# A change to a kernel

A Trainium2 kernel in raw Bass. Each change is traced through the code before it is run; then its result is given, and at the end why.

## The inputs

From the reference program:

~~~python
D_MODEL = 1024
BATCH = 1
SEQ = 512
DEPTH = 2
NORM_EPS = 1e-6
D_FF = 2816
D_MIX = D_MODEL
MLA_HEADS = 8
MLA_NOPE_DIM = 64
MLA_ROPE_DIM = 32
MLA_V_DIM = 64
MLA_QK_DIM = MLA_NOPE_DIM + MLA_ROPE_DIM
MLA_Q_RANK = 256
MLA_KV_RANK = 128
MLA_WIDTH = MLA_HEADS * MLA_V_DIM
ROPE_THETA = 10000.0
Q_BLOCK = 128
CONV_WIDTH = D_MIX // 4
CONV_KERNEL = 31
HY_WIDTH = D_MIX - MLA_WIDTH - CONV_WIDTH
HY_ORDER = 2
HY_SHORT_KERNEL = 3
HY_EMB_DIM = 33
HY_FILTER_DIM = 64
HY_FAST_DECAY_PCT = 0.3
HY_SLOW_DECAY_PCT = 1.5
HY_DECAY_TARGET = 1e-2
HY_FILTER_OUT = HY_ORDER * 2 * HY_WIDTH
IN_MLA_Q = MLA_Q_RANK
IN_MLA_KV = MLA_KV_RANK
IN_MLA_KPE = MLA_ROPE_DIM
IN_CONV = 2 * CONV_WIDTH
IN_HY = (HY_ORDER + 1) * HY_WIDTH
OFF_Q = 0
OFF_KV = OFF_Q + IN_MLA_Q
OFF_KPE = OFF_KV + IN_MLA_KV
OFF_CONV = OFF_KPE + IN_MLA_KPE
OFF_HY = OFF_CONV + IN_CONV
IN_COLS = OFF_HY + IN_HY
DEPTH_2 = 1
SSM_EXPAND = 2
SSM_D_INNER = SSM_EXPAND * D_MODEL
SSM_HEAD_DIM = 64
SSM_N_GROUPS = 4
def setup_inputs(seed=0):
    out = dict(first_inputs(seed))
    for name, value in second_inputs(seed + 1).items():
        if name != "x":
            out[name + "_2"] = value
    return out
def setup_inputs(seed=0):
    import zlib
    import numpy as np
    out = dict(_drawn_inputs(seed))
    spreads = {}
    factors = {'conv_ln_b': 3.616, 'hy_filt_freq': 5.08, 'b_gate_2': 26.432, 'conv_b_2': 8.0}
    for name, (base, spread) in spreads.items():
        noise = np.random.default_rng([zlib.crc32(name.encode()), seed]).standard_normal(out[name].shape)
        drawn = base * np.exp(spread * noise) if base else spread * noise
        out[name] = __import__('jax').numpy.asarray(drawn.astype(out[name].dtype))
    for name, factor in factors.items():
        out[name] = (out[name] * factor).astype(out[name].dtype)
    return out
~~~

## The kernel

This version passes the check below. Parts that the changes do not touch are left out, as marked.

~~~python
from contextlib import ExitStack, contextmanager
import concourse.bass as bass
from concourse import mybir
from concourse.alu_op_type import AluOpType as ALU
import numpy as np
ACT = mybir.ActivationFunctionType
F32 = mybir.dt.float32
F32R = mybir.dt.float32r
AX_X = mybir.AxisListType.X
P = 128
T = 512
D = 1024
DC = D // P
# ... lines 14 to 25 left out
CW = 256
# ... lines 27 to 39 left out
RES = 4
SG, SH, CH = 4, 8, T // P
# ... lines 42 to 48 stand in the diff
SLOT_STEPS = {
    "pe": {"w_split": 10, "tile_free": 9, "vt_ready": 3, "v_timed": 3, "soft_ready": 4, "soft_copied": 4,
           "soft_tail": 4, "soft_shifted": 4, "att_split": 1, "acc_free": 8, "qk_ready": 6},
    "act": {"v_turned": 3, "soft_shifted": 4, "soft_turned": 8, "att_mixed": 1},
    "dve": {"acc_free": 8, "tile_free": 9, "dve_step": 16, "tile_ready": 9, "soft_in": 4,
# ... lines 54 to 56 left out
LAYER_STEPS = {
    "pe": {"pair_free": 44, "w_split": 158, "x_split": 24, "x_summed": 24, "hidden_split": 44,
           "tile_free": 14, "ln_in": 1, "ln_squared": 2, "layer_loaded": 96, "filt_sine": 3,
           "spec_free": 24, "taps_magnitude": 8, "even_ready": 8, "signal_ready": 2, "signal_timed": 4,
           "out_spec_ready": 8, "norm_summed": 5, "norm_split": 11, "norm_rms": 6, "q_copied": 8,
# ... lines 62 to 80 left out
class Engine:
    def __init__(self, engine, passed):
        self.engine, self.passed = engine, passed
        self.sem_inc, self.dma_start, self.Fori = engine.sem_inc, engine.dma_start, engine.Fori
    def wait_ge(self, sem, value):
        self.engine.wait_ge(sem, value)
        if not isinstance(value, int):
            self.engine.sem_inc(self.passed, 1)
# ... lines 89 to 91 left out
    def at(self, sem):
        base, off = self.value.get(sem.name, (0, 0))
        return base + off
    def add(self, sem, k=1):
# ... lines 96 to 98 left out
    def next(self, sem, k=1):
        self.add(sem, k)
        return self.at(sem)
    @contextmanager
    def loop(self, times, steps):
        before = dict(self.value)
# ... lines 105 to 116 left out
def build(nc, io):
    ctx = ExitStack()
    with ctx:
        def sb(name, shape, dt=F32, where=ctx):
            return where.enter_context(nc.sbuf_tensor(name, shape, dt))
# ... lines 122 to 124 left out
        bank = [ctx.enter_context(nc.psum_tensor(f"bank{i}", [P, 512], F32)) for i in range(8)]
# ... lines 126 to 128 left out
        FILL = (5, 6, 7)
# ... lines 130 to 176 left out
        taps = sb("taps", [P, 2, 2, CW], F32, filt_mem)
# ... lines 178 to 208 left out
        ssm_sum = sb("ssm_sum", [P, DC, T], F32, two_mem)
        cols2 = sb("cols2", [P, SG * GROUP_COLS + 16 + 2], F32, two_mem)
        dt_time = sb("dt_time", [P, 2, CH, SG * SH], F32, two_mem)
        tri = sb("tri", [P, 2 * P], F32, two_mem)
        att_mem = ExitStack()
        dt_rows = sb("dt_rows", [SG * SH, 5, T], F32, att_mem)
        a_exp = sb("a_exp", [SG * SH, 1], F32, att_mem)
        mask = sb("mask", [P, RES, T + 2 * P], F32, att_mem)
        turn2 = sb("turn2", [P, 2, T], F32, att_mem)
# ... lines 218 to 226 left out
        att_hi = sb("att_hi", [P, T], F32R, att_mem)
# ... lines 228 to 234 stand in the diff
        a_gap = sb("a_gap", [P, CH, SH], F32, ssm_mem)
# ... lines 236 to 242 stand in the diff
        cb = trig
        state = sb("state", [P, CH - 1, T], F32, ssm_mem)
        chunk_mem = ExitStack()
        reach = sb("reach", [P, 4, T], F32, chunk_mem)
        x_time = sb("x_time", [P, CH, T], F32, chunk_mem)
        chunk_mem.close()
        ssm_hi = sb("ssm_hi", [P, 4, T], F32R, ssm_mem)
        ssm_lo = sb("ssm_lo", [P, 4, T], F32R, ssm_mem)
        left_mem = ExitStack()
        x_left = sb("x_left", [P, CH - 1, T], F32, left_mem)
# ... lines 253 to 259 stand in the diff
        ssm_mem.close()
        merge_mem = ExitStack()
# ... lines 262 to 265 left out
        merge_mem.close()
        two_mem.close()
# ... lines 268 to 297 left out
        acc_ready, acc_free = sem("acc_ready"), sem("acc_free")
        proj_ready, proj_free = sem("proj_ready"), sem("proj_free")
        conv_in, conv_out, z_scaled, z_out = (
            sem(n) for n in ("conv_in", "conv_out", "z_scaled", "z_out"))
# ... lines 302 to 304 left out
        att_gate_in, att_gate_open = sem("att_gate_in"), sem("att_gate_open")
        x_turned, x_timed, b_turned, b_timed, cb_ready, cb_masked, x_decayed, state_in, state_done = (
            sem(n) for n in ("x_turned", "x_timed", "b_turned", "b_timed", "cb_ready", "cb_masked",
# ... lines 308 to 319 left out
        norm_in, norm_squared, norm_summed, norm_sum, norm_rms, norm_scaled, norm_rounded, norm_split = (
# ... lines 321 to 339 left out
        def _(sp):
# ... lines 341 to 346 left out
            for to, name in ((ident, "ident"), (rope_cols, "rope_cols"), (positions, "positions")):
                sp.dma_start(to[:], io[name]).then_inc(consts_loaded, 16)
# ... lines 349 to 358 left out
        def _(pool):
            nc.gpsimd.memset(ones[:], 1.0).then_inc(consts_set, 1)
            nc.gpsimd.memset(eps[:], EPS).then_inc(consts_set, 1)
            def split_block(n, i, s, reuse):
                pool.wait_ge(w_loaded[s], i * 16 + 16)
                pool.sem_inc(pool_passed, 1)
                if reuse:
                    pool.wait_ge(w_begun, n)
                    pool.sem_inc(pool_passed, 1)
# ... lines 368 to 380 left out
            def long_conv(l):
# ... lines 382 to 394 left out
                product = tap(1)
                for j in range(1, TAPS):
                    pool.wait_ge(long_tap, added)
                    this = product
                    if j + 1 < TAPS:
                        product = tap(j + 1)
# ... lines 401 to 403 left out
                pool.sem_inc(long_done, 1)
# ... lines 405 to 414 left out
        def _(pe):
# ... lines 416 to 420 left out
            def take():
                pe.wait_ge(w_split, c.next(w_split))
                s = slot[0]
                slot[0] ^= 1
                fresh[0] = True
                return s
            def product(out, s, t, hi, lo, start, stop):
                hi_w, lo_w = w_hi[:, s, t * P:(t + 1) * P], w_lo[:, s, t * P:(t + 1) * P]
                first = nc.tensor.matmul(out, hi_w, hi, start=start, stop=False)
                if fresh[0]:
                    first.then_inc(w_begun, 1)
                    fresh[0] = False
                nc.tensor.matmul(out, hi_w, lo, start=False, stop=False)
                return nc.tensor.matmul(out, lo_w, hi, start=False, stop=stop)
            def project(out, arriving=0):
                s = take()
                for k in range(DC):
                    if arriving and (k == 0 or k >= arriving):
                        pe.wait_ge(x_split, c.next(x_split, 1 if k else arriving))
                    last = product(out, s, k, x_hi[:, k, :], x_lo[:, k, :], k == 0, k == DC - 1)
                return last
# ... lines 442 to 474 left out
            def ffn():
                def two_tiles(first=False):
                    for b in range(2):
                        pe.wait_ge(pair_free, c.next(pair_free))
                        project(bank[2 * b][:], arriving=5 if first and b == 0 else 0).then_inc(gate_ready, 1)
                        project(bank[2 * b + 1][:]).then_inc(up_ready, 1)
# ... lines 481 to 490 left out
            def in_projection(tiles, between):
                for n in range(tiles):
                    pe.wait_ge(tile_free, c.next(tile_free))
                    project(bank[RING[n % len(RING)]][:], arriving=2 if n == 0 else 0).then_inc(tile_ready, 1)
# ... lines 495 to 579 left out
            def mla():
                norm_sum_matmul(2)
                pe.wait_ge(norm_split, c.next(norm_split, 3))
                pe.wait_ge(norm_rms, c.next(norm_rms, 3))
                with c.loop(2, {"w_split": 2, "q_copied": 4, "q_roped": 4, "k_copied": 2, "v_copied": 2,
# ... lines 585 to 617 left out
                    for h in range(4):
# ... lines 619 to 623 left out
                        def turn(kt):
# ... lines 625 to 658 left out
            def accumulate(hi, lo, tiles):
                per = BLOCK // tiles
                for m in range(DC):
                    if m % per == 0:
                        s = take()
                    pe.wait_ge(acc_free, c.next(acc_free))
                    for k in range(tiles):
                        last = product(bank[m % 4][:], s, (m % per) * tiles + k, hi[k], lo[k],
                                       k == 0, k == tiles - 1)
                    last.then_inc(acc_ready, 1)
            def ring_tiles(n_tiles):
                for n in range(n_tiles):
                    if n == 3:
                        pe.wait_ge(acc_free, c.at(acc_free) + 4)
                    pe.wait_ge(tile_free, c.next(tile_free))
                    project(bank[RING[n % len(RING)]][:]).then_inc(tile_ready, 1)
            def value_tile(b):
                pe.wait_ge(tile_free, c.next(tile_free))
                pe.wait_ge(tile_free, c.at(tile_free) + len(RING) - 1)
                project(bank[b][:]).then_inc(tile_ready, 1)
            def attention_slot(more):
# ... lines 680 to 702 left out
                for r in range(RES):
# ... lines 704 to 706 left out
                    for n in range(RES + 2):
                        to = bank[5][:, n * P:(n + 1) * P] if n < RES else bank[6][:, (n - RES) * P:(n - RES + 1) * P]
                        last = nc.tensor.transpose(to, soft[:, r % 2, n * P:(n + 1) * P], ident[:])
                        if n == RES - 1 or n == RES + 1:
                            last.then_inc(soft_turned, 1)
                    if more and r < GROUPS:
# ... lines 713 to 719 left out
                last.then_inc(att_mixed, 1)
                c.add(soft_shifted, 2)
# ... lines 722 to 740 stand in the diff
                for ch in range(CH):
# ... lines 742 to 747 stand in the diff
                                               xs[:, 4, ch * P:(ch + 1) * P], ident[:])
                last.then_inc(b_turned, 1)
                for ch in range(CH):
                    rows = slice(ch * P, (ch + 1) * P)
# ... lines 752 to 758 stand in the diff
                for ch in range(CH):
                    if ch >= 2:
                        pe.wait_ge(x_timed, c.next(x_timed))
                    for i in range(4):
                        last = nc.tensor.transpose(bank[ch % 2][:, i * P:(i + 1) * P],
                                                   xs[:, i, ch * P:(ch + 1) * P], ident[:])
                    last.then_inc(x_turned, 1)
                proj_tile()
                pe.wait_ge(b_timed, c.next(b_timed))
                pe.wait_ge(cb_masked, c.next(cb_masked))
                if g:
                    pe.wait_ge(norm_rms, c.next(norm_rms))
                for ch in range(CH - 1):
                    pe.wait_ge(x_decayed, c.next(x_decayed))
# ... lines 773 to 779 stand in the diff
                                                start=True, stop=b == SUM_BANK)
                        if b != SUM_BANK:
                            after = after_hi[:].unsqueeze(1).broadcast_to([P, CH, P])
                            nc.tensor.matmul(bank[b][:].rearrange("p (c l) -> p c l", c=CH), ident_hi[:], after,
# ... lines 784 to 787 left out
                proj_tile()
                for pair in range(4):
# ... lines 790 to 793 left out
                    if pair in (1, 2, 3):
                        proj_tile()
# ... lines 796 to 804 stand in the diff
                                             start=True, stop=True)
                    for ch in range(1, CH):
                        last = nc.tensor.matmul(bank[2][:, ch * P:(ch + 1) * P],
# ... lines 808 to 821 stand in the diff
                sum_squares()
                for b in RING[:GROUPS]:
                    pe.wait_ge(tile_free, c.next(tile_free))
                    project(bank[b][:]).then_inc(tile_ready, 1)
# ... lines 826 to 828 left out
                pe.wait_ge(acc_free, c.at(acc_free) + 4)
                pe.wait_ge(dt_done, c.next(dt_done, 2))
                for what in range(2):
                    for t in range(CH):
                        at = (what * CH + t) * SG * SH
                        last = nc.tensor.transpose(bank[0][:, at:at + SG * SH],
                                                   dt_rows[:, what, t * P:(t + 1) * P],
# ... lines 836 to 850 stand in the diff
            sum_squares()
# ... lines 852 to 856 left out
        def _(act):
# ... lines 858 to 884 left out
            def link(ins, done=act_step):
                ins.then_inc(done, c.add(done))
                act.wait_ge(done, c.at(done))
# ... lines 888 to 909 left out
            def mixer(l, stage):
# ... lines 911 to 925 left out
                for n in range(2 * TT):
# ... lines 927 to 929 left out
                    nc.scalar.activation(taps_abs[:, n % 2], taps[:, n % 2], ACT.Abs).then_inc(taps_magnitude, 1)
# ... lines 931 to 992 left out
            def second_mixer():
                for to, name in ((cols2, "cols2"), (tri, "tri"), (mask, "mask"), (turn2, "turn2")):
                    act.dma_start(to[:], io[name]).then_inc(two_loaded, 16)
# ... lines 996 to 1028 left out
                act.dma_start(sel[:], io["sel"]).then_inc(group_loaded, 16)
                nc.scalar.activation(dt_time[:].rearrange("p a c h -> p (a c h)"),
                                     bank[0][:, 0:2 * CH * SG * SH], ACT.Copy).then_inc(dt_timed, 1)
                act.wait_ge(group_loaded, c.next(group_loaded, 16))
                nc.scalar.activation(ident_hi[:], ident[:], ACT.Copy).then_inc(sel_rounded, 1)
                nc.scalar.activation(after_hi[:], tri[:, P:2 * P], ACT.Copy).then_inc(sel_rounded, 1)
                nc.scalar.activation(sel_hi[:], sel[:], ACT.Copy).then_inc(sel_rounded, 1)
                def z_silu():
                    for i in range(4):
                        act.wait_ge(z_scaled, c.next(z_scaled))
                        nc.scalar.activation(z_act[:, i, :], z_act[:, i, :], ACT.Silu).then_inc(z_out, 1)
# ... lines 1040 to 1048 left out
                def gate_logits(m):
                    return xbc[:, SG % 2, m, :] if m < SSM_TILES else xbc_pad[:, m % 2, SSM_TAPS - 1:]
                def ssm_group(g):
                    act.wait_ge(rows_ready, c.next(rows_ready))
                    nc.scalar.activation(a_rows[0:SH, :], bank[1][0:SH, :], ACT.Copy).then_inc(rows_rounded, 1)
                    act.wait_ge(gap_ready, c.next(gap_ready))
                    nc.scalar.activation(a_left[:], a_gap[:], ACT.Exp).then_inc(left_ready, 1)
                    nc.scalar.activation(a_whole[:], a_cum[:, 1], ACT.Exp).then_inc(left_ready, 1)
# ... lines 1057 to 1062 stand in the diff
                        act.wait_ge(spread_ready, c.next(spread_ready))
                        nc.scalar.activation(scaled2[:, pair % 2, :], bank[SUM_BANK][:], ACT.Exp
                                             ).then_inc(pair_decay, 1)
                        for b in range(2):
                            at, h = 2 * (pair % 2) + b, 2 * pair + b
                            for ch in range(CH):
                                rows = slice(ch * P, (ch + 1) * P)
                                last = nc.scalar.activation(reach[:, at, rows], bank[b][:, rows], ACT.Exp,
                                                            bias=a_own[:, ch, h:h + 1])
# ... lines 1072 to 1074 left out
                    norm_rest([ssm_hi[:, i, :] for i in range(4)], T, out=rms2, via=scaled2)
                    if g + 1 < SG:
                        conv_silu(g + 1)
                        z_silu()
                    else:
                        for m in range(DC):
                            act.wait_ge(att_gate_in, c.next(att_gate_in))
# ... lines 1082 to 1088 stand in the diff
                for m in range(DC):
                    act.wait_ge(gate_logit, c.next(gate_logit))
                    nc.scalar.activation(gate_a[:, m % 2, :], gate_a[:, m % 2, :], ACT.Sigmoid,
                                         bias=cols2[:, SG * GROUP_COLS + m:SG * GROUP_COLS + m + 1]
# ... lines 1093 to 1113 left out
        def _(dve):
            dve = Engine(dve, dve_passed)
            c = Counts(dve)
            dve.sem_inc(pair_free, 2)
            def link(ins, done=dve_step):
                ins.then_inc(done, c.add(done))
                dve.wait_ge(done, c.at(done))
# ... lines 1121 to 1126 left out
            def add_squares(chunks):
                for m in chunks:
                    dve.wait_ge(x_squared, c.next(x_squared))
                    if m == 1:
                        link(nc.vector.tensor_tensor(square_sum[:], square[:, 0, :], square[:, 1, :], ALU.add))
                        dve.sem_inc(x_summed, c.add(x_summed, 2))
# ... lines 1133 to 1173 left out
            def norm_squares(n_tiles, sq=0):
                dve.sem_inc(norm_in, 1)
# ... lines 1176 to 1182 left out
                dve.sem_inc(norm_summed, 1)
# ... lines 1184 to 1207 left out
            def mixer(stage):
# ... lines 1209 to 1213 left out
                def gated_input(i):
                    tile_out(conv_a)
                    tile_out(conv_g)
                    dve.sem_inc(gate_in, 1)
# ... lines 1218 to 1269 left out
                dve.sem_inc(latent_ready, 1)
                dve.sem_inc(signal_ready, 1)
                for o in range(2):
                    for t in range(TT):
# ... lines 1274 to 1283 left out
                        dve.sem_inc(spec_free, 1)
# ... lines 1285 to 1290 left out
                    for f in range(FT):
# ... lines 1292 to 1299 left out
                        dve.sem_inc(spec_free, 1)
# ... lines 1301 to 1303 left out
                for o in range(2):
# ... lines 1305 to 1309 left out
                    else:
                        dve.sem_inc(signal_ready, 1)
# ... lines 1312 to 1318 left out
                    for f in range(FT):
# ... lines 1320 to 1325 left out
                        dve.sem_inc(spec_free, 1)
# ... lines 1327 to 1330 left out
                    if o == 0:
                        dve.wait_ge(long_done, c.next(long_done))
                        dve.sem_inc(ln_in, 1)
# ... lines 1334 to 1389 left out
            def add_outputs(total, first=False):
                for m in range(DC):
                    dve.wait_ge(acc_ready, c.next(acc_ready))
                    if first:
                        link(nc.vector.tensor_copy(total[:, m, :], bank[m % 4][:]), acc_free)
                    else:
                        link(nc.vector.tensor_tensor(total[:, m, :], total[:, m, :], bank[m % 4][:], ALU.add), acc_free)
# ... lines 1397 to 1400 left out
            def value_tile(g, b):
# ... lines 1402 to 1404 left out
                dve.sem_inc(vt_ready, 1)
# ... lines 1406 to 1444 left out
            projected = [0]
            def proj_out(dst):
                n = projected[0]
                projected[0] += 1
                dve.wait_ge(proj_ready, c.next(proj_ready))
                link(nc.vector.tensor_tensor(dst, bank[FILL[n % len(FILL)]][:], rstd[:], ALU.mult), proj_free)
            def z_tile(i):
                proj_out(z_act[:, i, :])
                dve.sem_inc(z_scaled, 1)
            def conv_tile(k):
                proj_out(xbc_pad[:, k % 2, SSM_TAPS - 1:])
            def conv_taps(g, k):
# ... lines 1457 to 1461 left out
                for j in range(1, SSM_TAPS):
                    link(nc.vector.scalar_tensor_tensor(out, src[:, j:j + T], cols2[:, w + j:w + j + 1], out,
                                                        ALU.mult, ALU.add),
# ... lines 1465 to 1470 stand in the diff
                heads = lambda v: v.rearrange("p (h n) -> p h n", h=SH)
                wide = lambda v: v.unsqueeze(2).broadcast_to([P, SH, 64])
                def arrive(k):
# ... lines 1474 to 1481 stand in the diff
                dve.wait_ge(sums_ready, c.next(sums_ready))
                link(nc.vector.tensor_copy(a_cum[:].rearrange("p a c h -> p (a c h)"), bank[0][:, 0:2 * CH * SH]))
# ... lines 1484 to 1492 stand in the diff
                    nc.vector.tensor_tensor(heads(x_time[:, ch, :]), heads(bank[ch % 2][:]),
                                            wide(dt_time[:, 0, ch, g * SH:(g + 1) * SH]), ALU.mult
                                            ).then_inc(x_timed, c.add(x_timed))
                    if ch:
                        dve.wait_ge(x_timed, c.at(x_timed) - 1)
# ... lines 1498 to 1509 stand in the diff
                    link(nc.vector.tensor_tensor(heads(state[:, ch, :]), heads(state[:, ch - 1, :]),
# ... lines 1511 to 1518 stand in the diff
                        dve.wait_ge(reach_exp, c.next(reach_exp))
# ... lines 1520 to 1528 stand in the diff
                    nc.vector.scalar_tensor_tensor(out, out, cols2[:, skip:skip + 1], bank[3][:], ALU.mult, ALU.add)
                    link(nc.vector.tensor_tensor(scaled2[:, pair % 2, P:T], bank[2][:, P:T], scaled2[:, pair % 2, P:T],
                                                 ALU.mult), y_taken)
# ... lines 1532 to 1563 stand in the diff
                heads = slice(0, SG * SH)
                dve.wait_ge(tile_ready, c.next(tile_ready))
# ... lines 1566 to 1569 left out
                for n in range(2):
                    link(nc.vector.tensor_tensor(turn2[:, n, :], turn2[:, n, :], rstd[:], ALU.mult))
# ... lines 1572 to 1588 left out
                    attention_slot(True)
                attention_slot(False)
# ... lines 1591 to 1598 stand in the diff
                for g in range(SG):
                    ssm_group(g)
# ... lines 1601 to 1610 stand in the diff
                         merged_ready)
                    dve.wait_ge(merged_rounded, c.next(merged_rounded))
# ... lines 1613 to 1616 left out
            dve.sem_inc(acc_free, 4)
            c.add(acc_free, 4)
            dve.sem_inc(tile_free, len(RING))
            c.add(tile_free, len(RING))
            dve.sem_inc(spec_free, 2)
# ... lines 1622 to 1735 left out
def transforms():
# ... lines 1737 to 1742 left out
    return np.stack(out).astype(np.float32)
def slot_blocks(w_qkv, w_out, j):
    w = w_qkv.reshape(D, 3, 12, HD)
    heads = lambda n, j: [b for g in range(GROUPS) for b in width_blocks(w[:, n, 4 * g + j])]
    ahead = heads(2, j + 1) if j + 1 < 4 else []
    if j < 0:
        return ahead
    return heads(0, j) + heads(1, j) + ahead + [block_of(tiles_of(w_out[j * HD:(j + 1) * HD])[0])]
def z_blocks(w_z, g):
    return width_blocks(w_z[:, g * T:(g + 1) * T])
def group_tiles(w_x, w_b, w_c, g):
    wide, narrow = slice(g * T, (g + 1) * T), slice(g * P, (g + 1) * P)
    return width_blocks(w_b[:, narrow]) + width_blocks(w_c[:, narrow]) + width_blocks(w_x[:, wide])
def group_out(w_out, g):
    t = tiles_of(w_out[g * T:(g + 1) * T])
    return [block_of(t[k, m + a] for a in range(2) for k in range(4)) for m in range(0, DC, 2)]
def second_blocks(i):
    z, xbc, dt, qkv, gates = np.split(i["w_in_2"][0], np.cumsum([2048, 3072, 32, 4608]), 1)
    out = width_blocks(np.concatenate([dt, np.zeros((D, P - 32), np.float32)], 1))
    for j in range(-1, 4):
# ... lines 1763 to 1773 stand in the diff
    cols = np.zeros((P, SG * GROUP_COLS + 18), np.float32)
    channels = lambda v: (v[..., :2048], v[..., 2048:2560], v[..., 2560:])
    for g in range(SG):
        at = g * GROUP_COLS
# ... lines 1778 to 1780 left out
        cols[:, at + G_CONV_W:at + G_CONV_B] = w.T.reshape(SSM_TILES, P, SSM_TAPS).transpose(1, 0, 2).reshape(P, -1)
        cols[:, at + G_CONV_B:at + G_SKIP] = columns(pick(i["conv_b_2"][0]))
        cols[:, at + G_SKIP:at + G_NORM] = columns(np.repeat(i["d_skip_2"][0][g * SH:(g + 1) * SH], 64))
        cols[:, at + G_NORM:at + GROUP_COLS] = columns(i["ssm_norm_2"][0][g * T:(g + 1) * T])
    cols[:, SG * GROUP_COLS:DT_COLS] = columns(i["b_gate_2"][0])
    cols[:SG * SH, DT_COLS] = i["dt_bias_2"][0]
    cols[:SG * SH, DT_COLS + 1] = i["a_log_2"][0]
    return cols
def second_tables():
    q = np.arange(P)[:, None]
    mask = np.full((P, RES, T + 2 * P), MASKED, np.float32)
    for r in range(RES):
        tq = 4 * q + r
        for rk in range(RES):
            tk = 4 * np.arange(P)[None] + rk
            ok = (tk <= tq) & (tq - tk <= 128)
            mask[:, r, rk * P:(rk + 1) * P][ok] = 0.0
        i = np.arange(P)[None]
        mask[:, r, T:T + P][i <= q] = 0.0
        mask[:, r, T + P:][(i <= q) & ((q - i) % 4 == 0)] = 0.0
    half = HD // 2
    inv = np.float32(10000.0) ** (-np.arange(half, dtype=np.float32) / half)
# ... lines 1803 to 1816 stand in the diff
    for l in range(LAYERS):
# ... lines 1818 to 1825 left out
    return {
        "w": np.stack(blocks),
        "x": i["x"][0].T.reshape(DC, P, T).transpose(1, 0, 2),
        "gains": np.concatenate(gains, 1),
        "ident": np.eye(P, dtype=np.float32),
        "rope_cols": rope_columns(),
        "positions": np.broadcast_to(i["positions"][0][None], (P, T)),
        "layer_cols": layer_columns(i),
        "filt_w": np.stack([np.concatenate([np.concatenate([i["hy_filt_w1"][l], np.zeros((FILT - EMB, FILT), np.float32)]),
# ... lines 1835 to 1838 left out
        "decay_back": np.array([[0.0]] + [[1.0]] * (P - 1), np.float32),
# ... lines 1840 to 1842 left out
    }
def kernel(**inputs):
    import concourse.bacc as _bacc
    from concourse.bass_utils import run_bass_kernel_spmd as _run
    nc = _bacc.Bacc("TRN2", target_bir_lowering=False, num_devices=1)
    arrays, io = {}, {}
    for name, a in arrange({n: np.asarray(v) for n, v in inputs.items()}).items():
        a = np.ascontiguousarray(a)
        arrays["in_" + name] = a
# ... lines 1852 to 1855 left out
    return out.transpose(1, 0, 2).reshape(D, T).T[None]
~~~

## The check

Each version is built for the chip and then run in the instruction-level simulator with its race detector on. The run must end, and the outputs must be finite and agree with the reference within bounds. A version can fail by a data race, a semaphore race, a deadlock, NaN or inf, wrong values, a read of memory that it has not written, or a refusal by the build. The simulator fills memory that was never written with NaN and refuses most reads of bytes that still belong to an earlier tile.

## Change 1, to the kernel above

~~~diff
--- before.py
+++ after.py
@@ -42,7 +42,6 @@
 SSM_TILES = 6
 SSM_ORDER = (4, 5, 0, 1, 2, 3)
 SSM_TAPS = 4
-SEL_ROWS = 32 + SH
 MASKED = -1e30
 G_CONV_W, G_CONV_B, G_SKIP, G_NORM, GROUP_COLS = np.cumsum([0, SSM_TILES * SSM_TAPS, SSM_TILES, 4, 4]).tolist()
 DT_COLS = SG * GROUP_COLS + 16
@@ -228,7 +227,7 @@
         att_lo = sb("att_lo", [P, T], F32R, att_mem)
         att_mem.close()
         ssm_mem = ExitStack()
-        sel_hi = sb("sel_hi", [SEL_ROWS, 12 * P], F32R, ssm_mem)
+        sel_hi = sb("sel_hi", [P, 12 * P], F32R, ssm_mem)
         ident_hi = sb("ident_hi", [P, P], F32R, ssm_mem)
         after_hi = sb("after_hi", [P, P], F32R, ssm_mem)
         a_cum = sb("a_cum", [P, 2, CH, SH], F32, ssm_mem)
@@ -236,7 +235,7 @@
         a_own = sb("a_own", [P, CH, SH], F32, ssm_mem)
         a_left = sb("a_left", [P, CH, SH], F32, ssm_mem)
         a_whole = sb("a_whole", [P, CH, SH], F32, ssm_mem)
-        a_rows = sb("a_rows", [SEL_ROWS, T], F32R, ssm_mem)
+        a_rows = sb("a_rows", [P, T], F32R, ssm_mem)
         xbc = sb("xbc", [P, 2, SSM_TILES, T], F32, ssm_mem)
         xbc_pad = sb("xbc_pad", [P, 2, T + SSM_TAPS - 1], F32, ssm_mem)
         z_act = sb("z_act", [P, 4, T], F32, ssm_mem)
@@ -253,7 +252,7 @@
         b_time = sb("b_time", [P, CH, P], F32, left_mem)
         left_mem.close()
         sel_mem = ExitStack()
-        sel = sb("sel", [SEL_ROWS, 12 * P], F32, sel_mem)
+        sel = sb("sel", [P, 12 * P], F32, sel_mem)
         sel_mem.close()
         scaled2 = sb("scaled2", [P, 2, T], F32, ssm_mem)
         rms2 = sb("rms2", [P, T], F32, ssm_mem)
@@ -722,19 +721,28 @@
                 pe.wait_ge(att_split, c.next(att_split))
                 accumulate([att_hi[:]], [att_lo[:]], 1)
             projected = [0]
-            def proj_tile():
+            def fill_bank():
                 n = projected[0]
                 projected[0] += 1
                 if n >= len(FILL):
                     pe.wait_ge(proj_free, n + 1 - len(FILL))
-                project(bank[FILL[n % len(FILL)]][:]).then_inc(proj_ready, 1)
+                return bank[FILL[n % len(FILL)]]
+            def proj_tile():
+                project(fill_bank()[:]).then_inc(proj_ready, 1)
+            def out_block(waits=0):
+                s = take()
+                if waits:
+                    pe.wait_ge(norm_split, c.next(norm_split, waits))
+                for m in range(2):
+                    to = fill_bank()
+                    for k in range(4):
+                        last = product(to[:], s, 4 * m + k, ssm_hi[:, k, :], ssm_lo[:, k, :], k == 0, k == 3)
+                    last.then_inc(proj_ready, 1)
             def ssm_group(g):
                 own = slice(g * SH, (g + 1) * SH)
                 xs = xbc[:, g % 2]
                 tri_on = tri[:, 0:P]
                 a_g = dt_time[:, 1, :, own]
-                if g:
-                    pe.wait_ge(acc_free, c.at(acc_free) + 4)
                 columns = lambda n: bank[0][:, n * CH * SH:(n + 1) * CH * SH].rearrange("p (c h) -> p c h", c=CH)
                 nc.tensor.matmul(columns(0), tri_on, a_g, start=True, stop=True)
                 nc.tensor.matmul(columns(1), ones[:], a_g, start=True, stop=True).then_inc(sums_ready, 1)
@@ -742,6 +750,11 @@
                     last = nc.tensor.matmul(bank[1][0:SH, ch * P:(ch + 1) * P], dt_time[:, 1, ch, own], tri_on,
                                             start=True, stop=True)
                 last.then_inc(rows_ready, 1)
+                if g:
+                    out_block(4)
+                else:
+                    proj_tile()
+                    proj_tile()
                 pe.wait_ge(conv_out, c.next(conv_out, 2))
                 for ch in range(CH):
                     last = nc.tensor.transpose(bank[2][:, ch * P:(ch + 1) * P],
@@ -752,7 +765,10 @@
                     last = nc.tensor.matmul(bank[3][:, rows], xs[:, 4, rows], xs[:, 5, rows],
                                             start=True, stop=True)
                 last.then_inc(cb_ready, 1)
-                proj_tile()
+                if g:
+                    out_block()
+                else:
+                    proj_tile()
                 pe.wait_ge(gap_ready, c.next(gap_ready))
                 pe.wait_ge(rows_split, c.next(rows_split))
                 pe.wait_ge(conv_out, c.next(conv_out, 4))
@@ -773,7 +789,10 @@
                     nc.tensor.matmul(bank[2 + ch][:], b_time[:, ch, :], x_left[:, ch, :], start=True, stop=True
                                      ).then_inc(state_in, 1)
                 pe.wait_ge(x_timed, c.next(x_timed, 2))
-                proj_tile()
+                if g:
+                    out_block()
+                else:
+                    proj_tile()
                 def spread(pair):
                     for n, b in zip((2 * pair, 2 * pair + 1, SH + pair), (0, 1, SUM_BANK)):
                         last = nc.tensor.matmul(bank[b][:], sel_hi[:, n * P:(n + 1) * P], a_rows[:],
@@ -796,9 +815,9 @@
                     pe.wait_ge(reach_done, c.next(reach_done, 2))
                     if pair:
                         pe.wait_ge(y_taken, c.next(y_taken))
-                    for b in range(2):
-                        h = 2 * pair + b
-                        for ch in range(CH):
+                    for ch in range(CH):
+                        for b in range(2):
+                            h = 2 * pair + b
                             nc.tensor.matmul(bank[3][b * 64:(b + 1) * 64, ch * P:(ch + 1) * P],
                                              x_time[:, ch, h * 64:(h + 1) * 64],
                                              reach[:, 2 * (pair % 2) + b, ch * P:(ch + 1) * P],
@@ -808,14 +827,14 @@
                                                 state[:, ch - 1, pair * P:(pair + 1) * P],
                                                 xs[:, 5, ch * P:(ch + 1) * P], start=True, stop=True)
                     last.then_inc(y_parts, 1)
-                proj_tile()
+                if g:
+                    out_block()
+                else:
+                    proj_tile()
                 pe.wait_ge(y_taken, c.next(y_taken))
                 norm_sum_matmul(4)
-                if g + 1 < SG:
+                for n in range(4 if g == 0 else 5 if g + 1 < SG else 3):
                     proj_tile()
-                    proj_tile()
-                pe.wait_ge(norm_split, c.next(norm_split, 4))
-                accumulate([ssm_hi[:, k, :] for k in range(4)], [ssm_lo[:, k, :] for k in range(4)], 4)
             def second_mixer():
                 pe.wait_ge(tile_free, c.next(tile_free))
                 project(bank[RING[-1]][:], arriving=1).then_inc(tile_ready, 1)
@@ -836,15 +855,16 @@
                                                    ident[0:SG * SH, 0:SG * SH])
                 last.then_inc(dt_turned, 1)
                 pe.wait_ge(dt_timed, c.next(dt_timed))
-                for n in range(4 + SSM_TILES):
+                for n in range(SSM_TILES):
                     proj_tile()
                 pe.wait_ge(sel_rounded, c.next(sel_rounded, 3))
                 for g in range(SG):
                     ssm_group(g)
                 c.add(norm_rms)
-                pe.wait_ge(acc_free, c.at(acc_free) + 4)
-                for m in range(DC):
+                for m in range(0, DC, 2):
                     proj_tile()
+                    proj_tile()
+                    out_block(0 if m else 4)
                 pe.wait_ge(proj_free, projected[0])
                 down(merged_hi, merged_lo, 4, merged_split)
             c.add(x_split, DC)
@@ -1057,6 +1077,8 @@
                     act.wait_ge(b_turned, c.next(b_turned))
                     nc.scalar.activation(b_time[:].rearrange("p c n -> p (c n)"), bank[2][:], ACT.Copy
                                          ).then_inc(b_timed, 1)
+                    if g == 0:
+                        z_silu()
                     for pair in range(4):
                         if pair >= 2:
                             square_of(g, pair - 2)
@@ -1082,7 +1104,6 @@
                             nc.scalar.activation(gate_logits(m), gate_logits(m), ACT.Sigmoid,
                                                  bias=cols2[:, SG * GROUP_COLS + 8 + m:SG * GROUP_COLS + 9 + m]
                                                  ).then_inc(att_gate_open, 1)
-                z_silu()
                 conv_silu(0)
                 for g in range(SG):
                     ssm_group(g)
@@ -1465,6 +1486,18 @@
                          conv_in if j == SSM_TAPS - 1 else dve_step)
             def gate_logits(m):
                 return xbc[:, SG % 2, m, :] if m < SSM_TILES else xbc_pad[:, m % 2, SSM_TAPS - 1:]
+            def att_gate(m):
+                proj_out(gate_logits(m))
+                dve.sem_inc(att_gate_in, 1)
+            def out_block(g, n):
+                for m in (2 * n, 2 * n + 1):
+                    b = bank[FILL[projected[0] % len(FILL)]]
+                    projected[0] += 1
+                    dve.wait_ge(proj_ready, c.next(proj_ready))
+                    if g == 0:
+                        link(nc.vector.tensor_copy(ssm_sum[:, m, :], b[:]), proj_free)
+                    else:
+                        link(nc.vector.tensor_tensor(ssm_sum[:, m, :], ssm_sum[:, m, :], b[:], ALU.add), proj_free)
             def ssm_group(g):
                 more = g + 1 < SG
                 xs, at_g = xbc[:, g % 2], g * GROUP_COLS
@@ -1474,8 +1507,7 @@
                     if more:
                         conv_tile(k)
                     else:
-                        proj_out(gate_logits(k))
-                        dve.sem_inc(att_gate_in, 1)
+                        att_gate(k)
                 def taps(k):
                     if more:
                         conv_taps(g + 1, k)
@@ -1484,9 +1516,21 @@
                 link(nc.vector.tensor_scalar(a_own[:], a_cum[:, 0], -1.0, None, ALU.mult))
                 link(nc.vector.tensor_tensor(a_gap[:], a_cum[:, 1], a_cum[:, 0], ALU.subtract), gap_ready)
                 dve.wait_ge(rows_rounded, c.next(rows_rounded))
-                link(nc.vector.tensor_tensor(a_rows[32:SEL_ROWS, :], bank[1][0:SH, :], a_rows[0:SH, :].bitcast(F32),
+                link(nc.vector.tensor_tensor(a_rows[32:32 + SH, :], bank[1][0:SH, :], a_rows[0:SH, :].bitcast(F32),
                                              ALU.subtract), rows_split)
-                arrive(0)
+                if g:
+                    out_block(g - 1, 0)
+                else:
+                    z_tile(0)
+                    z_tile(1)
+                dve.wait_ge(cb_ready, c.next(cb_ready))
+                link(nc.vector.tensor_tensor(cb[:].rearrange("p (c l) -> p c l", c=CH),
+                                             bank[3][:].rearrange("p (c l) -> p c l", c=CH),
+                                             tri[:, 0:P].unsqueeze(1).broadcast_to([P, CH, P]), ALU.mult), cb_masked)
+                if g:
+                    out_block(g - 1, 1)
+                else:
+                    z_tile(2)
                 dve.wait_ge(left_ready, c.next(left_ready, 2))
                 for ch in range(CH):
                     dve.wait_ge(x_turned, c.next(x_turned))
@@ -1498,12 +1542,7 @@
                         nc.vector.tensor_tensor(heads(x_left[:, ch - 1, :]), heads(x_time[:, ch - 1, :]),
                                                 wide(a_left[:, ch - 1, :]), ALU.mult
                                                 ).then_inc(x_decayed, c.add(x_decayed))
-                dve.wait_ge(cb_ready, c.next(cb_ready))
-                link(nc.vector.tensor_tensor(cb[:].rearrange("p (c l) -> p c l", c=CH),
-                                             bank[3][:].rearrange("p (c l) -> p c l", c=CH),
-                                             tri[:, 0:P].unsqueeze(1).broadcast_to([P, CH, P]), ALU.mult), cb_masked)
-                taps(0)
-                arrive(1)
+                arrive(0)
                 dve.wait_ge(state_in, c.next(state_in, CH - 1))
                 link(nc.vector.tensor_copy(state[:, 0, :], bank[2][:]))
                 for ch in range(1, CH - 1):
@@ -1511,8 +1550,11 @@
                                                  wide(a_whole[:, ch, :]), ALU.mult))
                     link(nc.vector.tensor_tensor(state[:, ch, :], state[:, ch, :], bank[2 + ch][:], ALU.add),
                          state_done if ch == CH - 2 else dve_step)
-                taps(1)
-                arrive(2)
+                taps(0)
+                if g:
+                    out_block(g - 1, 2)
+                else:
+                    z_tile(3)
                 def reach_end(pair):
                     for b in range(2):
                         at = 2 * (pair % 2) + b
@@ -1520,9 +1562,10 @@
                         nc.vector.tensor_tensor(reach[:, at, :], reach[:, at, :], cb[:], ALU.mult
                                                 ).then_inc(reach_done, c.add(reach_done))
                 reach_end(0)
-                taps(2)
-                arrive(3)
-                dve.wait_ge(z_out, c.next(z_out, 4))
+                arrive(1)
+                taps(1)
+                if g == 0:
+                    dve.wait_ge(z_out, c.next(z_out, 4))
                 for pair in range(4):
                     dve.wait_ge(y_parts, c.next(y_parts))
                     out, skip = xs[:, pair, :], at_g + G_SKIP + pair
@@ -1532,32 +1575,38 @@
                     if pair + 1 < 4:
                         reach_end(pair + 1)
                     link(nc.vector.tensor_tensor(out[:, P:T], out[:, P:T], scaled2[:, pair % 2, P:T], ALU.add))
+                    if g and pair == 0:
+                        dve.wait_ge(z_out, c.next(z_out, 4))
                     link(nc.vector.tensor_tensor(out, out, z_act[:, pair, :], ALU.mult), y_gated)
                     if pair >= 2:
                         dve.wait_ge(norm_squared, c.next(norm_squared, 2 if pair == 2 else 1))
                         link(nc.vector.tensor_tensor(square_sum[:], square[:, 0, :] if pair == 2 else square_sum[:],
                                                      square[:, pair - 1, :], ALU.add))
                     if pair < 3:
-                        taps(3 + pair)
-                    if pair < 2:
-                        arrive(4 + pair)
-                    elif more:
-                        z_tile(pair - 2)
-                    else:
-                        arrive(4 + pair)
+                        arrive(2 + pair)
+                        taps(2 + pair)
                 dve.wait_ge(norm_squared, c.next(norm_squared))
                 link(nc.vector.tensor_tensor(square_sum[:], square_sum[:], square[:, 3, :], ALU.add))
                 dve.sem_inc(norm_summed, 1)
+                if g:
+                    out_block(g - 1, 3)
+                else:
+                    arrive(5)
+                    taps(5)
                 norm_scale(4, [xs[:, i, :] for i in range(4)], at_g + G_NORM, [ssm_hi[:, i, :] for i in range(4)],
                            [ssm_lo[:, i, :] for i in range(4)], gain=cols2, out=rms2, via=scaled2)
+                if g:
+                    arrive(5)
+                    taps(5)
                 if more:
-                    z_tile(2)
-                    z_tile(3)
+                    for i in range(4):
+                        z_tile(i)
                 else:
+                    att_gate(6)
+                    att_gate(7)
                     for m in range(DC):
                         dve.wait_ge(att_gate_open, c.next(att_gate_open))
                         link(nc.vector.tensor_tensor(att_sum[:, m, :], att_sum[:, m, :], gate_logits(m), ALU.mult))
-                add_outputs(ssm_sum, g == 0)
             def second_mixer():
                 reciprocal_rms()
                 dve.wait_ge(two_loaded, c.next(two_loaded, 64))
@@ -1591,8 +1640,6 @@
                 dve.wait_ge(dt_timed, c.next(dt_timed))
                 link(nc.vector.memset(a_rows[:].bitcast(F32), 0.0))
                 link(nc.vector.memset(xbc_pad[:, :, 0:SSM_TAPS - 1], 0.0))
-                for i in range(4):
-                    z_tile(i)
                 for k in range(SSM_TILES):
                     conv_tile(k)
                     conv_taps(0, k)
@@ -1601,10 +1648,11 @@
                 def gate_tile(m):
                     proj_out(gate_a[:, m % 2, :])
                     dve.sem_inc(gate_logit, 1)
-                gate_tile(0)
                 for m in range(DC):
-                    if m + 1 < DC:
+                    if m % 2 == 0:
+                        gate_tile(m)
                         gate_tile(m + 1)
+                        out_block(SG - 1, m // 2)
                     dve.wait_ge(gate_open, c.next(gate_open))
                     link(nc.vector.tensor_tensor(gate_a[:, m % 2, :], gate_a[:, m % 2, :], ssm_sum[:, m, :], ALU.mult))
                     link(nc.vector.tensor_tensor(merged[:], gate_a[:, m % 2, :], att_sum[:, m, :], ALU.add),
@@ -1763,11 +1811,17 @@
         out += slot_blocks(qkv, i["w_att_out_2"][0], j)
     w_x, w_b, w_c = np.split(xbc, [2048, 2560], 1)
     gates = width_blocks(gates)
-    out += z_blocks(z, 0) + group_tiles(w_x, w_b, w_c, 0)
+    out += group_tiles(w_x, w_b, w_c, 0)
+    beside = z_blocks(z, 0)
     for g in range(SG):
-        out += group_tiles(w_x, w_b, w_c, g + 1) + z_blocks(z, g + 1) if g + 1 < SG else gates[DC:]
-        out += group_out(i["w_ssm_out_2"][0], g)
-    out += gates[:DC]
+        ahead = group_tiles(w_x, w_b, w_c, g + 1) + z_blocks(z, g + 1) if g + 1 < SG else gates[DC:]
+        if g:
+            out += [beside[0], beside[1], ahead[0], beside[2]] + ahead[1:5] + [beside[3]] + ahead[5:]
+        else:
+            out += beside[0:3] + [ahead[0], beside[3]] + ahead[1:]
+        beside = group_out(i["w_ssm_out_2"][0], g)
+    for n in range(4):
+        out += gates[2 * n:2 * n + 2] + [beside[n]]
     out += down_blocks(i["w_mix_out_2"][0])
     return out + ffn_blocks(i["w_ffn_gate_2"][0], i["w_ffn_up_2"][0], i["w_ffn_down_2"][0])
 def second_columns(i):
@@ -1803,14 +1857,14 @@
     ang = (np.arange(T, dtype=np.float32)[None] * inv[:, None].astype(np.float32)).astype(np.float32)
     cos, sin = np.cos(ang), np.sin(ang)
     turn = np.stack([np.concatenate([cos, cos]), np.concatenate([sin, -sin])], 1).astype(np.float32)
-    sel = np.zeros((SEL_ROWS, 12, P), np.float32)
+    sel = np.zeros((P, 12, P), np.float32)
     for h in range(SH):
         for row in (h, 32 + h):
             sel[row, h] = 1.0
             sel[row, SH + h // 2, 64 * (h % 2):64 * (h % 2 + 1)] = 1.0
     tri = np.triu(np.ones((P, P), np.float32))
     after = np.where(tri > 0, 0.0, MASKED).astype(np.float32)
-    return {"mask": mask, "turn2": turn, "sel": sel.reshape(SEL_ROWS, 12 * P),
+    return {"mask": mask, "turn2": turn, "sel": sel.reshape(P, 12 * P),
             "tri": np.concatenate([tri, after], 1)}
 def arrange(i):
     blocks = []
~~~

### Trace

1. The diff, in order.
   - `SEL_ROWS` goes. `sel_hi`, `a_rows`, `sel` and the host table `sel` become 128 partitions, with the same bytes per partition.
   - PE gets `fill_bank` and `out_block`, in banks `FILL = (5, 6, 7)` with `proj_ready`/`proj_free`. `accumulate` and the `acc_free` waits leave `ssm_group`. The output product of group g moves into group g+1.
   - The y matmuls into bank 3 swap the `ch` and `b` loops.
   - ACT moves the first `z_silu` into group 0.
   - DVE gets `att_gate` and `out_block(g, n)`, and `arrive`, `taps` and `z_tile` move.
   - The merge loop takes two gate tiles and then an output block.
   - Host block order is rewritten.

2. `sel` at 128 rows. Row 40 onward of the host table is zero, and `nc.vector.memset(a_rows[:].bitcast(F32), 0.0)` covers all of `a_rows`. ACT writes rows 0 to 7 and DVE rows 32 to 39, so contraction over 128 rows adds zeros. All rows of `sel_hi` come from `sel[:]`. Start partitions 0 and 32 are unchanged. This closes.

3. Does the weight order match?
   - Before group 0, PE takes six tiles, which `group_tiles` 0 supplies.
   - Group 0 takes z0, z1, then z2 after `cb_ready`, ahead0 after `x_turned`, z3 after `x_timed`, ahead1 before the pairs, ahead2 to 4 in pairs 1 to 3, ahead5 after them, then four: ahead6 to 9. The host gives `beside[0:3] + [ahead[0], beside[3]] + ahead[1:]`, which agrees.
   - Group 1 takes out0, out1, ahead0, out2, ahead1 to 4, out3, ahead5 to 9. This agrees too.
   - Group 3 ends with three tiles, ahead5 to 7, matching eight gate blocks. The tail is gate, gate, out four times.
   
   `group_out` orders a block as `a` then `k`, so index `4 * m + k` is right.

4. Does DVE consume in that order? Group 0: z 0, 1, 2, `arrive(0)`, z 3, `arrive(1)`, then `arrive(2)` to `arrive(4)`, `arrive(5)`, four z. Group 1: out 0, out 1, `arrive(0)`, out 2, `arrive(1)` to `arrive(4)`, out 3, `arrive(5)`, four z. Group 3 ends in `att_gate(6)` and `att_gate(7)`. Both sides agree, and bank index n % 3 advances by one per tile and two per output block on both.

5. Could `proj_free` close a cycle? At group 0, tiles n = 6, 7, 8 need `proj_free` 4, 5, 6, which the six conv tiles supply. n = 9 needs 7, which z_tile(0) gives after `rows_split`, and that needs only `rows_ready` and `sums_ready`, already issued. At the group end PE holds five tiles after `norm_sum_matmul`. DVE's `norm_scale` needs that sum, issued ahead of them, so it moves. The first `z_silu` stands after `b_timed` on ACT, and z_tile(3) needs `state_in`, which does not depend on ACT after `b_timed`. No cycle appears.

6. PSUM without the `acc_free` waits. Output products now land in banks 5 to 7, so banks 0 to 3 have no accumulate reader left. Banks 0 and 1 are last read by ACT's reach exponentials, and PE has waited `reach_done`, which follows `reach_exp`. Banks 2 and 3 are guarded by the last `y_taken`. In the swapped y loop every matmul is `start=True, stop=True`, so clearing the bits of a bank and quadrant loses no partial sum (the Trainium skill's PSUM page states that `first_mm` clears bits, not data).

7. Lifetime of the moved read. `out_block` reads `ssm_hi[:, k, :]` and `ssm_lo[:, k, :]` of group g during group g+1. Who writes those bytes in between? The allocation reads:
   `chunk_mem = ExitStack()`, `reach = sb("reach", [P, 4, T], F32, chunk_mem)`, `x_time = sb("x_time", [P, CH, T], F32, chunk_mem)`, `chunk_mem.close()`, `ssm_hi = sb("ssm_hi", [P, 4, T], F32R, ssm_mem)`, `ssm_lo = ...`.
   Each of the four takes 4 × 512 × 4 = 8192 bytes per partition. After the close, the freed range starts where `state` ends. So `ssm_hi` takes the range of `reach`, and `ssm_lo` that of `x_time`. The diff leaves these lines alone.

8. Was that sharing sound before? The old group wrote `ssm_hi`/`ssm_lo` in `norm_scale`, after the last y matmul had read `reach` and `x_time`. It then accumulated, and DVE's `add_outputs` waited for all eight products before the next group wrote `x_time`. The lifetimes were disjoint.

9. The new order, group 1. On DVE:
   - `norm_scale` of group 0 writes both halves.
   - `out_block(0, 0)` and `out_block(0, 1)` take products issued before `x_time` changes, through `proj_ready`. Those are sound.
   - Then `for ch in range(CH)` writes `x_time[:, ch, :]`, ch 0 to 3, over `ssm_lo` tiles 0 to 3.

   On PE, `pe.wait_ge(x_timed, c.next(x_timed, 2))` follows the two earlier `x_timed` waits, so all four writes have landed. Then comes the third `out_block()`. It runs `product(to[:], s, 4 * m + k, ssm_hi[:, k, :], ssm_lo[:, k, :], ...)`, reading under the name `ssm_lo` bytes that `x_time` of group 1 last wrote. No write of `ssm_lo` intervenes; the next is group 1's `norm_scale`.

10. The fourth `out_block()` stands after the pair loop. By then ACT has exponentiated into `reach[:, at, rows]` and DVE has multiplied by `cb`, so `ssm_hi` tiles 0 to 3 are decay matrices as well. Groups 2 and 3 repeat both. The output blocks of group 3 in the merge loop do not, since no further group writes the chunk range.

11. Is it a race rather than a stale read? The `x_time` write is ordered before the third block's read by `x_timed`, and after the second block's read by DVE's `proj_ready` wait. `reach` writes follow `spread_ready`, which PE issues after the third block; the fourth follows `reach_done`. Every pair is ordered, so the detector has nothing to report there. The values are finite, so NaN is not implied.

12. The remaining places. `gate_a[:, m % 2]` is rewritten at even m only after the linked merge of the previous pair. `gate_logits` use `xbc[:, 0]` while group 3 reads `xbc[:, 1]`. The lines for `merge_mem` are left out; nothing printed shows it reaching the `ssm_hi` range, which starts about 53000 bytes into `ssm_mem`.

13. Weighing. The certain fault on every schedule is the third output block of group 1: it reads `ssm_lo` over bytes that belong to `x_time`. The check refuses most reads of bytes holding another tile's data, and that refusal would come before any output comparison. Without such a refusal the same read would give finite wrong values, since `x_time` would enter as the low half. The forecast is a read of another tile's bytes, with wrong values as the second possibility.

Verdict before the run: it reads memory that it has not written, or goes out of bounds (chance of passing: 4 in 100).

### Result

The version read memory that it had not written, or went out of bounds.

~~~text
RuntimeError: Attempt to read data for sbuf tensor ssm_lo (id: 96) accessed memory that's potentially conflicting with
  - x_time (line 120, 
~~~

## Trying a fix

Steps 7 and 9 found it: `ssm_lo` lies on the bytes of `x_time`, both named by the message, whose line 120 is the allocation in `sb`; step 10 adds `ssm_hi` on `reach`. The repair supplies separate bytes for both pairs and lays `reach` over `x_left` and `b_time` instead.

~~~diff
--- before.py
+++ after.py
@@ -242,8 +242,4 @@
         cb = trig
         state = sb("state", [P, CH - 1, T], F32, ssm_mem)
-        chunk_mem = ExitStack()
-        reach = sb("reach", [P, 4, T], F32, chunk_mem)
-        x_time = sb("x_time", [P, CH, T], F32, chunk_mem)
-        chunk_mem.close()
         ssm_hi = sb("ssm_hi", [P, 4, T], F32R, ssm_mem)
         ssm_lo = sb("ssm_lo", [P, 4, T], F32R, ssm_mem)
@@ -255,4 +251,6 @@
         sel = sb("sel", [P, 12 * P], F32, sel_mem)
         sel_mem.close()
+        reach = sb("reach", [P, 4, T], F32, ssm_mem)
+        x_time = sb("x_time", [P, CH, T], F32, ssm_mem)
         scaled2 = sb("scaled2", [P, 2, T], F32, ssm_mem)
         rms2 = sb("rms2", [P, T], F32, ssm_mem)
~~~

`ssm_hi` and `ssm_lo` keep their bytes to themselves through the fourth block. `x_left` plus `b_time` fill exactly the 8192 bytes of `reach`; PE reads them before the matmuls behind `spread_ready`, and the next group rewrites them after the y products. The peak of `ssm_mem` grows by 14336 bytes per partition, from 77600 to 91936. The base below it is left out, so running out of SBUF is the main risk. Chance of passing: 58 in 100.

The patched version was refused by the build.

~~~text
AssertionError: ran out of SBUF while allocating tensor x_time (dt.float32[128, 4, 512]); need 8192B, have 1600B (base=227744, top=229344)
  line 1906, in kernel: build(nc, io)
  line 254, in build: x_time = sb("x_time", [P, CH, T], F32, ssm_mem)
  line 120, in sb: return where.enter_context(nc.sbuf_tensor(name, shape, dt))
~~~

### A second try, on top of the first

The first try named the right fault, but its patch fell short: placed side by side, the tensors do not fit. `ssm_mem` reaches 53024 + 16384 + 8192 = 77600 bytes before `x_time`, which needs 8192 against 1600 left (229344 - 227744), with `scaled2` and `rms2` still to come. So the sharing has to stay, and the lifetimes must separate instead. Each group's four output blocks must be consumed before DVE writes `x_time` in the next group. Two blocks can stand after `rows_ready` and two after `cb_ready`, still in banks 5 to 7; DVE's eight `proj_ready` waits then precede its first `x_time` write. Tile 5 takes the fourth block's old place, and the host order becomes `beside + ahead`.

~~~diff
--- before.py
+++ after.py
@@ -242,4 +242,8 @@
         cb = trig
         state = sb("state", [P, CH - 1, T], F32, ssm_mem)
+        chunk_mem = ExitStack()
+        reach = sb("reach", [P, 4, T], F32, chunk_mem)
+        x_time = sb("x_time", [P, CH, T], F32, chunk_mem)
+        chunk_mem.close()
         ssm_hi = sb("ssm_hi", [P, 4, T], F32R, ssm_mem)
         ssm_lo = sb("ssm_lo", [P, 4, T], F32R, ssm_mem)
@@ -251,6 +255,4 @@
         sel = sb("sel", [P, 12 * P], F32, sel_mem)
         sel_mem.close()
-        reach = sb("reach", [P, 4, T], F32, ssm_mem)
-        x_time = sb("x_time", [P, CH, T], F32, ssm_mem)
         scaled2 = sb("scaled2", [P, 2, T], F32, ssm_mem)
         rms2 = sb("rms2", [P, T], F32, ssm_mem)
@@ -751,4 +753,5 @@
                 if g:
                     out_block(4)
+                    out_block()
                 else:
                     proj_tile()
@@ -765,4 +768,5 @@
                 last.then_inc(cb_ready, 1)
                 if g:
+                    out_block()
                     out_block()
                 else:
@@ -788,7 +792,5 @@
                                      ).then_inc(state_in, 1)
                 pe.wait_ge(x_timed, c.next(x_timed, 2))
-                if g:
-                    out_block()
-                else:
+                if g == 0:
                     proj_tile()
                 def spread(pair):
@@ -826,11 +828,8 @@
                                                 xs[:, 5, ch * P:(ch + 1) * P], start=True, stop=True)
                     last.then_inc(y_parts, 1)
-                if g:
-                    out_block()
-                else:
-                    proj_tile()
+                proj_tile()
                 pe.wait_ge(y_taken, c.next(y_taken))
                 norm_sum_matmul(4)
-                for n in range(4 if g == 0 else 5 if g + 1 < SG else 3):
+                for n in range(4 if g + 1 < SG else 2):
                     proj_tile()
             def second_mixer():
@@ -1519,4 +1518,5 @@
                 if g:
                     out_block(g - 1, 0)
+                    out_block(g - 1, 1)
                 else:
                     z_tile(0)
@@ -1527,5 +1527,6 @@
                                              tri[:, 0:P].unsqueeze(1).broadcast_to([P, CH, P]), ALU.mult), cb_masked)
                 if g:
-                    out_block(g - 1, 1)
+                    out_block(g - 1, 2)
+                    out_block(g - 1, 3)
                 else:
                     z_tile(2)
@@ -1550,7 +1551,5 @@
                          state_done if ch == CH - 2 else dve_step)
                 taps(0)
-                if g:
-                    out_block(g - 1, 2)
-                else:
+                if g == 0:
                     z_tile(3)
                 def reach_end(pair):
@@ -1587,14 +1586,8 @@
                 link(nc.vector.tensor_tensor(square_sum[:], square_sum[:], square[:, 3, :], ALU.add))
                 dve.sem_inc(norm_summed, 1)
-                if g:
-                    out_block(g - 1, 3)
-                else:
-                    arrive(5)
-                    taps(5)
+                arrive(5)
+                taps(5)
                 norm_scale(4, [xs[:, i, :] for i in range(4)], at_g + G_NORM, [ssm_hi[:, i, :] for i in range(4)],
                            [ssm_lo[:, i, :] for i in range(4)], gain=cols2, out=rms2, via=scaled2)
-                if g:
-                    arrive(5)
-                    taps(5)
                 if more:
                     for i in range(4):
@@ -1815,5 +1808,5 @@
         ahead = group_tiles(w_x, w_b, w_c, g + 1) + z_blocks(z, g + 1) if g + 1 < SG else gates[DC:]
         if g:
-            out += [beside[0], beside[1], ahead[0], beside[2]] + ahead[1:5] + [beside[3]] + ahead[5:]
+            out += beside + ahead
         else:
             out += beside[0:3] + [ahead[0], beside[3]] + ahead[1:]
~~~

All reads of `ssm_hi` and `ssm_lo` now end before `x_time` and later `reach` are written, and the layout is the one that fitted. PE, DVE and host agree: four blocks, tiles 0 to 5, then four z tiles, or two gates in group 3. The ring is emptied in issue order, and no cycle shows. What remains is a fault hidden by the first, likely in the left-out merge lines. Chance of passing: 85 in 100.

The patched version passed the check.

The run confirms that the moved blocks end the conflict; it was not run on a chip. This cures the fault. The slot after `x_timed` loses its filler in groups 1 to 3. No hunk was tested alone; the first two only restore the layout of change 1. "the sharing has to stay" goes beyond the refusal, which rules out that layout alone.

## Why change 1 failed

The rule that decides the case is that most reads of a tile are refused once another tile has written its bytes, until it is itself written again; the stated check and the first message give it. Before the change the lifetimes were disjoint, because the group's own `accumulate` and `add_outputs` ended them.

By the code a chip would be harmed: the semaphores order the overwrite before the read, so wrong low halves enter the product. Not run.

The trace in hindsight. The forecast was right, by the real cause. Steps 7 and 9 decided it.

Step 5 is false where it says "At the group end PE holds five tiles": `range(4 if g == 0 else 5 if g + 1 < SG else 3)` gives four in group 0, the group under discussion, five in groups 1 and 2, and three in group 3. The conclusion is unaffected. Steps 8 and 9 credit `norm_scale` alone with writing both halves, which the printed code does not show: ACT's `norm_rest` is handed `ssm_hi` too, and both bodies are left out. The overwrite of `ssm_lo` does not depend on it.

The 8192 bytes and the 53024 behind "about 53000" recount. Step 12 left `merge_mem` open, its lines being left out; the patched version still runs group 3's blocks in the merge loop, and it passed. The overwrite of `ssm_hi` by `reach` at the fourth block follows from the code, but the failing run stopped earlier. The patched version removes that hazard too, by order: the bytes stay shared.

To carry over. When a change moves a read of a buffer into the next loop trip, find which tensors share its bytes through a closed allocation scope, and check that none is written between the buffer's last write and the moved read.
